# Order of VectorE work in the pairwise down projection: low-part split, running sums and PSUM evacuation

A Trainium2 kernel in raw Bass, reviewed for correctness before it was run.

## The reference

~~~python
import jax, jax.numpy as jnp
from jax import lax
import numpy as np
D_MODEL = 1024
BATCH = 1
SEQ = 512
DEPTH = 1
DEC_BATCH = 8
DEC_SEQ = 4
PAST_LEN = 4096
PAGE_SIZE = 128
MLA_HEADS = 8
QK_NOPE_DIM = 64
QK_ROPE_DIM = 32
V_HEAD_DIM = 64
Q_LORA_RANK = 384
KV_LORA_RANK = 256
KV_CACHE_DIM = KV_LORA_RANK + QK_ROPE_DIM
ROPE_THETA = 10000.0
MLA_SCALE = (QK_NOPE_DIM + QK_ROPE_DIM) ** -0.5
Q_BLOCK = 128
LRU_WIDTH = D_MODEL // 2
LRU_BLOCKS = 8
LRU_BLOCK_DIM = LRU_WIDTH // LRU_BLOCKS
LRU_C = 8.0
CONV_WIDTH = 4
MIX_OUT = MLA_HEADS * V_HEAD_DIM + LRU_WIDTH
IN_PROJ_DIM = Q_LORA_RANK + KV_LORA_RANK + QK_ROPE_DIM + 2 * LRU_WIDTH
IN_SPLITS = (Q_LORA_RANK, Q_LORA_RANK + KV_LORA_RANK, Q_LORA_RANK + KV_LORA_RANK + QK_ROPE_DIM,
             Q_LORA_RANK + KV_LORA_RANK + QK_ROPE_DIM + LRU_WIDTH)
N_MEM = 256
MEM_HEADS = 4
MEM_HEAD_DIM = D_MODEL // MEM_HEADS
D_FF = 4 * D_MODEL
EPS = 1e-6
F32 = jnp.float32
kernel_name = "hybrid_mla_rglru_memory_decode_step"
def rmsnorm(x, g):
    xf = x.astype(F32)
    y = xf * lax.rsqrt(jnp.mean(xf * xf, axis=-1, keepdims=True) + EPS)
    return (y * g.astype(F32)).astype(x.dtype)
def rope_angles(pos):
    inv = ROPE_THETA ** (-jnp.arange(0, QK_ROPE_DIM, 2, dtype=F32) / QK_ROPE_DIM)
    ang = pos.astype(F32)[:, None] * inv[None, :]
    return jnp.cos(ang), jnp.sin(ang)
def apply_rope(x, cos, sin):
    x1, x2 = jnp.split(x.astype(F32), 2, axis=-1)
    return jnp.concatenate([x1 * cos - x2 * sin, x1 * sin + x2 * cos], axis=-1).astype(x.dtype)
def mixer_in(h, pos, lp):
    B, S = h.shape[:2]
    z = h @ lp["w_in"]
    q_lat, kv_lat, k_rope, lru_x, lru_gate = jnp.split(z, IN_SPLITS, axis=-1)
    cos, sin = rope_angles(pos)
    q = (rmsnorm(q_lat, lp["q_norm_g"]) @ lp["w_q_up"]).reshape(B, S, MLA_HEADS, QK_NOPE_DIM + QK_ROPE_DIM)
    q_nope = q[..., :QK_NOPE_DIM]
    q_rope = apply_rope(q[..., QK_NOPE_DIM:], cos[:, None, :], sin[:, None, :])
    rows = jnp.concatenate([rmsnorm(kv_lat, lp["kv_norm_g"]), apply_rope(k_rope, cos, sin)], axis=-1)
    return q_nope, q_rope, rows, lru_x, lru_gate
def mla_prompt(q_nope, q_rope, rows, lp):
    B, S = rows.shape[:2]
    c, kr = rows[..., :KV_LORA_RANK], rows[..., KV_LORA_RANK:]
    k_nope = jnp.einsum('bsc,chd->bshd', c, lp["w_uk"])
    v = jnp.einsum('bsc,chd->bshd', c, lp["w_uv"])
    nb = S // Q_BLOCK
    qn = q_nope.reshape(B, nb, Q_BLOCK, MLA_HEADS, QK_NOPE_DIM).transpose(1, 0, 2, 3, 4)
    qr = q_rope.reshape(B, nb, Q_BLOCK, MLA_HEADS, QK_ROPE_DIM).transpose(1, 0, 2, 3, 4)
    kpos = jnp.arange(S)
    def block(args):
        i, qn_b, qr_b = args
        s = (jnp.einsum('bqhd,bkhd->bhqk', qn_b, k_nope) + jnp.einsum('bqhr,bkr->bhqk', qr_b, kr)).astype(F32) * MLA_SCALE
        qpos = i * Q_BLOCK + jnp.arange(Q_BLOCK)
        s = jnp.where(kpos[None, :] <= qpos[:, None], s, -jnp.inf)
        p = jax.nn.softmax(s, axis=-1).astype(v.dtype)
        return jnp.einsum('bhqk,bkhd->bqhd', p, v)
    o = lax.map(block, (jnp.arange(nb), qn, qr))
    return o.transpose(1, 0, 2, 3, 4).reshape(B, S, MLA_HEADS * V_HEAD_DIM)
def mla_sample(q_nope, q_rope, new_rows, cache_l, page_table, lp):
    Bd, T = new_rows.shape[:2]
    past = cache_l[page_table].reshape(Bd, -1, KV_CACHE_DIM)
    q_lat = jnp.einsum('bthd,chd->bthc', q_nope, lp["w_uk"])
    pc, pr = past[..., :KV_LORA_RANK], past[..., KV_LORA_RANK:]
    nc, nr = new_rows[..., :KV_LORA_RANK], new_rows[..., KV_LORA_RANK:]
    s_past = jnp.einsum('bthc,bkc->bhtk', q_lat, pc) + jnp.einsum('bthr,bkr->bhtk', q_rope, pr)
    s_new = jnp.einsum('bthc,bkc->bhtk', q_lat, nc) + jnp.einsum('bthr,bkr->bhtk', q_rope, nr)
    s_new = jnp.where(jnp.tril(jnp.ones((T, T), dtype=bool)), s_new.astype(F32), -jnp.inf)
    s = jnp.concatenate([s_past.astype(F32), s_new], axis=-1) * MLA_SCALE
    p = jax.nn.softmax(s, axis=-1).astype(new_rows.dtype)
    n_past = past.shape[1]
    ctx = jnp.einsum('bhtk,bkc->bthc', p[..., :n_past], pc) + jnp.einsum('bhtk,bkc->bthc', p[..., n_past:], nc)
    o = jnp.einsum('bthc,chd->bthd', ctx, lp["w_uv"])
    return o.reshape(Bd, T, MLA_HEADS * V_HEAD_DIM)
def causal_conv(x, buf, w, b):
    T = x.shape[1]
    xp = jnp.concatenate([buf.astype(x.dtype), x], axis=1)
    y = b + sum(xp[:, j:j + T] * w[j] for j in range(CONV_WIDTH))
    return y, xp[:, -(CONV_WIDTH - 1):]
def rg_lru(x, h0, lp):
    B, T, _ = x.shape
    xb = x.reshape(B, T, LRU_BLOCKS, LRU_BLOCK_DIM)
    r = jax.nn.sigmoid(jnp.einsum('btnd,nde->btne', xb, lp["lru_w_a"]).reshape(B, T, LRU_WIDTH) + lp["lru_b_a"])
    i = jax.nn.sigmoid(jnp.einsum('btnd,nde->btne', xb, lp["lru_w_x"]).reshape(B, T, LRU_WIDTH) + lp["lru_b_x"])
    log_a = -LRU_C * r.astype(F32) * jax.nn.softplus(-lp["lru_lambda"].astype(F32))
    a = jnp.exp(log_a)
    u = (x * i).astype(F32) * jnp.sqrt(-jnp.expm1(2.0 * log_a))
    def step(h, au):
        a_t, u_t = au
        h = a_t * h + u_t
        return h, h
    hT, hs = lax.scan(step, h0.astype(F32), (a.transpose(1, 0, 2), u.transpose(1, 0, 2)))
    return hs.transpose(1, 0, 2).astype(x.dtype), hT.astype(x.dtype)
def recurrent_branch(lru_x, lru_gate, conv_buf, h0, lp):
    xc, new_buf = causal_conv(lru_x, conv_buf, lp["conv_w"], lp["conv_b"])
    y, hT = rg_lru(xc, h0, lp)
    return y * jax.nn.gelu(lru_gate), hT, new_buf
def mixer_out(attn, rec, lp):
    return jnp.concatenate([attn, rec], axis=-1) @ lp["w_out"]
def mem_kv(mem, lp):
    B = mem.shape[0]
    m = rmsnorm(mem, lp["mem_norm_g"])
    k = (m @ lp["w_mem_k"]).reshape(B, N_MEM, MEM_HEADS, MEM_HEAD_DIM)
    v = (m @ lp["w_mem_v"]).reshape(B, N_MEM, MEM_HEADS, MEM_HEAD_DIM)
    return k, v
def mem_attend(h, k, v, lp):
    B, S = h.shape[:2]
    q = (h @ lp["w_mem_q"]).reshape(B, S, MEM_HEADS, MEM_HEAD_DIM)
    s = jnp.einsum('bshd,bmhd->bhsm', q, k).astype(F32) * (MEM_HEAD_DIM ** -0.5)
    p = jax.nn.softmax(s, axis=-1).astype(v.dtype)
    o = jnp.einsum('bhsm,bmhd->bshd', p, v).reshape(B, S, D_MODEL)
    return o @ lp["w_mem_o"]
def sq_relu_mlp(h, lp):
    return jnp.square(jax.nn.relu(h @ lp["w_up"])) @ lp["w_down"]
def setup_inputs(seed: int = 0) -> dict:
    key = jax.random.key(seed)
    ks = iter(jax.random.split(key, 64))
    def nrm(shape, scale):
        return jax.random.normal(next(ks), shape, F32) * scale
    def gain(shape):
        return 1.0 + 0.02 * jax.random.normal(next(ks), shape, F32)
    n_pages = PAST_LEN // PAGE_SIZE
    n_used = DEC_BATCH * n_pages
    n_pool = n_used + n_used // 4
    x_prompt = nrm((BATCH, SEQ, D_MODEL), 1.0)
    x_sample = nrm((DEC_BATCH, DEC_SEQ, D_MODEL), 1.0)
    cache_mla = nrm((DEPTH, n_pool, PAGE_SIZE, KV_CACHE_DIM), 1.0)
    cache_mem_k = nrm((DEPTH, DEC_BATCH, N_MEM, MEM_HEADS, MEM_HEAD_DIM), 1.0)
    cache_mem_v = nrm((DEPTH, DEC_BATCH, N_MEM, MEM_HEADS, MEM_HEAD_DIM), 1.0)
    state_lru_h = nrm((DEPTH, DEC_BATCH, LRU_WIDTH), 0.5)
    state_conv = nrm((DEPTH, DEC_BATCH, CONV_WIDTH - 1, LRU_WIDTH), 1.0)
    page_table = jax.random.permutation(next(ks), n_pool)[:n_used].reshape(DEC_BATCH, n_pages).astype(jnp.int32)
    mem_prompt = nrm((BATCH, N_MEM, D_MODEL), 1.0)
    a0 = jax.random.uniform(next(ks), (DEPTH, LRU_WIDTH), F32, 0.9, 0.999)
    base = a0 ** (1.0 / LRU_C)
    lru_lambda = jnp.log(base) - jnp.log1p(-base)
    return {
        "x_prompt": x_prompt,
        "x_sample": x_sample,
        "cache_mla": cache_mla,
        "cache_mem_k": cache_mem_k,
        "cache_mem_v": cache_mem_v,
        "state_lru_h": state_lru_h,
        "state_conv": state_conv,
        "page_table": page_table,
        "mem_prompt": mem_prompt,
        "norm_mix_g": gain((DEPTH, D_MODEL)),
        "w_in": nrm((DEPTH, D_MODEL, IN_PROJ_DIM), D_MODEL ** -0.5),
        "q_norm_g": gain((DEPTH, Q_LORA_RANK)),
        "w_q_up": nrm((DEPTH, Q_LORA_RANK, MLA_HEADS * (QK_NOPE_DIM + QK_ROPE_DIM)), Q_LORA_RANK ** -0.5),
        "kv_norm_g": gain((DEPTH, KV_LORA_RANK)),
        "w_uk": nrm((DEPTH, KV_LORA_RANK, MLA_HEADS, QK_NOPE_DIM), KV_LORA_RANK ** -0.5),
        "w_uv": nrm((DEPTH, KV_LORA_RANK, MLA_HEADS, V_HEAD_DIM), KV_LORA_RANK ** -0.5),
        "conv_w": nrm((DEPTH, CONV_WIDTH, LRU_WIDTH), CONV_WIDTH ** -0.5),
        "conv_b": nrm((DEPTH, LRU_WIDTH), 0.01),
        "lru_w_a": nrm((DEPTH, LRU_BLOCKS, LRU_BLOCK_DIM, LRU_BLOCK_DIM), LRU_BLOCK_DIM ** -0.5),
        "lru_b_a": nrm((DEPTH, LRU_WIDTH), 0.01),
        "lru_w_x": nrm((DEPTH, LRU_BLOCKS, LRU_BLOCK_DIM, LRU_BLOCK_DIM), LRU_BLOCK_DIM ** -0.5),
        "lru_b_x": nrm((DEPTH, LRU_WIDTH), 0.01),
        "lru_lambda": lru_lambda,
        "w_out": nrm((DEPTH, MIX_OUT, D_MODEL), MIX_OUT ** -0.5),
        "norm_mem_g": gain((DEPTH, D_MODEL)),
        "mem_norm_g": gain((DEPTH, D_MODEL)),
        "w_mem_q": nrm((DEPTH, D_MODEL, D_MODEL), D_MODEL ** -0.5),
        "w_mem_k": nrm((DEPTH, D_MODEL, D_MODEL), D_MODEL ** -0.5),
        "w_mem_v": nrm((DEPTH, D_MODEL, D_MODEL), D_MODEL ** -0.5),
        "w_mem_o": nrm((DEPTH, D_MODEL, D_MODEL), D_MODEL ** -0.5),
        "norm_mlp_g": gain((DEPTH, D_MODEL)),
        "w_up": nrm((DEPTH, D_MODEL, D_FF), D_MODEL ** -0.5),
        "w_down": nrm((DEPTH, D_FF, D_MODEL), D_FF ** -0.5),
        "final_norm_g": gain((D_MODEL,)),
    }
def reference(x_prompt, x_sample, cache_mla, cache_mem_k, cache_mem_v, state_lru_h, state_conv, page_table,
              mem_prompt, norm_mix_g, w_in, q_norm_g, w_q_up, kv_norm_g, w_uk, w_uv, conv_w, conv_b,
              lru_w_a, lru_b_a, lru_w_x, lru_b_x, lru_lambda, w_out, norm_mem_g, mem_norm_g,
              w_mem_q, w_mem_k, w_mem_v, w_mem_o, norm_mlp_g, w_up, w_down, final_norm_g):
    xp, xs = x_prompt, x_sample
    B, S = xp.shape[:2]
    Bd, T = xs.shape[:2]
    pos_p = jnp.arange(S)
    pos_s = PAST_LEN + jnp.arange(T)
    rows_p, rows_s, memk_p, memv_p, h_p, h_s, conv_p, conv_s = [], [], [], [], [], [], [], []
    for l in range(DEPTH):
        lp = dict(w_in=w_in[l], q_norm_g=q_norm_g[l], w_q_up=w_q_up[l], kv_norm_g=kv_norm_g[l],
                  w_uk=w_uk[l], w_uv=w_uv[l], conv_w=conv_w[l], conv_b=conv_b[l],
                  lru_w_a=lru_w_a[l], lru_b_a=lru_b_a[l], lru_w_x=lru_w_x[l], lru_b_x=lru_b_x[l],
                  lru_lambda=lru_lambda[l], w_out=w_out[l], mem_norm_g=mem_norm_g[l],
                  w_mem_q=w_mem_q[l], w_mem_k=w_mem_k[l], w_mem_v=w_mem_v[l], w_mem_o=w_mem_o[l],
                  w_up=w_up[l], w_down=w_down[l])
        h = rmsnorm(xp, norm_mix_g[l])
        qn, qr, rows, lx, lg = mixer_in(h, pos_p, lp)
        attn = mla_prompt(qn, qr, rows, lp)
        rec, hT, cbuf = recurrent_branch(lx, lg, jnp.zeros((B, CONV_WIDTH - 1, LRU_WIDTH), xp.dtype),
                                         jnp.zeros((B, LRU_WIDTH), xp.dtype), lp)
        xp = xp + mixer_out(attn, rec, lp)
        mk, mv = mem_kv(mem_prompt, lp)
        xp = xp + mem_attend(rmsnorm(xp, norm_mem_g[l]), mk, mv, lp)
        xp = xp + sq_relu_mlp(rmsnorm(xp, norm_mlp_g[l]), lp)
        rows_p.append(rows); memk_p.append(mk); memv_p.append(mv); h_p.append(hT); conv_p.append(cbuf)
        h = rmsnorm(xs, norm_mix_g[l])
        qn, qr, rows, lx, lg = mixer_in(h, pos_s, lp)
        attn = mla_sample(qn, qr, rows, cache_mla[l], page_table, lp)
        rec, hT, cbuf = recurrent_branch(lx, lg, state_conv[l], state_lru_h[l], lp)
        xs = xs + mixer_out(attn, rec, lp)
        xs = xs + mem_attend(rmsnorm(xs, norm_mem_g[l]), cache_mem_k[l], cache_mem_v[l], lp)
        xs = xs + sq_relu_mlp(rmsnorm(xs, norm_mlp_g[l]), lp)
        rows_s.append(rows); h_s.append(hT); conv_s.append(cbuf)
    y_prompt = rmsnorm(xp, final_norm_g)
    y_sample = rmsnorm(xs, final_norm_g)
    return (y_prompt, y_sample, jnp.stack(rows_p), jnp.stack(rows_s), jnp.stack(memk_p), jnp.stack(memv_p),
            jnp.stack(h_p), jnp.stack(h_s), jnp.stack(conv_p), jnp.stack(conv_s))
_drawn_inputs = setup_inputs
def setup_inputs(seed=0):
    import zlib
    import numpy as np
    out = dict(_drawn_inputs(seed))
    spreads = {}
    factors = {'cache_mla': 2.934,
     'norm_mix_g': 2.912,
     'q_norm_g': 8.0,
     'kv_norm_g': 3.076,
     'lru_b_a': 8.0,
     'lru_b_x': 8.0,
     'norm_mem_g': 8.0,
     'mem_norm_g': 2.804,
     'norm_mlp_g': 3.118,
     'final_norm_g': 2.842}
    for name, (base, spread) in spreads.items():
        noise = np.random.default_rng([zlib.crc32(name.encode()), seed]).standard_normal(out[name].shape)
        drawn = base * np.exp(spread * noise) if base else spread * noise
        out[name] = __import__('jax').numpy.asarray(drawn.astype(out[name].dtype))
    for name, factor in factors.items():
        out[name] = (out[name] * factor).astype(out[name].dtype)
    return out
~~~

## The kernel before

This version passed the check below.

Parts that the change does not touch are left out, as marked.

~~~python
import concourse.bass as bass
from concourse import mybir
from contextlib import ExitStack
F32 = mybir.dt.float32
F32R = mybir.dt.float32r
I32 = mybir.dt.int32
U32 = mybir.dt.uint32
ALU = mybir.AluOpType
ACT = mybir.ActivationFunctionType
AX = mybir.AxisListType.X
D, TP, BD, TD = 1024, 512, 8, 4
TS = BD * TD
T = TP + TS
HALF = T // 2
KD = D // 128
PAGES, PAGE, POOL = 32, 128, 320
H, DN, DR, DV = 8, 64, 32, 64
QR, CR = 384, 256
ROW = CR + DR
LW = 512
NW = LW // 128
NIN = QR + CR + DR + 2 * LW
M, MH, MD = 256, 4, 256
FF = 4096
GROUPS = 4
EPS = 1e-6
MLA_SCALE = float((DN + DR) ** -0.5)
MEM_SCALE = float(MD ** -0.5)
A_N = 4 * H
NH = 2 * BD
# ... lines 31 to 38 left out
NVEC = _n
U_IN, U_MK, U_MV, U_QU, U_UV, U_UK = 0, 14, 22, 30, 36, 37
U_OUT, U_MQ, U_MO, U_MLP = 38, 46, 54, 62
T_IN, T_MK, T_MV, T_QU, T_UV, T_UK = 0, 14, 22, 30, 36, 40
T_OUT, T_MQ, T_MO, T_MLP = 44, 52, 60, 68
IN_COLS = [QR + CR + DR + 128 * i for i in range(4)] + [384, 512, 576, 0, 128, 256] \
    + [QR + CR + DR + LW + 128 * i for i in range(4)]
I_LX, I_C, I_KR, I_Q, I_GATE = 0, 4, 6, 7, 10
NORMS = [("c", 2), ("q", 3)]
NORM_BASE = [sum(k for _, k in NORMS[:i]) for i in range(len(NORMS))]
PAIRS = 4
PRODUCTS = ("A11_B11", "S1_R1", "S3_R3", "A12_B21", "S2_R2", "A22_R4", "S4_B22")
BANK_OF = (0, 2, 3, 0, 1, 3, 2)
POOL_LOW = (0, 2, 3, 5)
DVE_LOW = (1, 4, 6)
REST_0, HALF_0, HI_0 = 128, 17, 32
ORDER = (2, 3, 1, 0)
# ... lines 56 to 63 left out
def build(nc, x_prompt, x_sample, cache_mla, cache_mem_k, cache_mem_v, state_lru_h, state_conv, page_table,
# ... lines 65 to 71 left out
    with ctx:
        def sem(name):
            return ctx.enter_context(nc.semaphore(name))
# ... lines 75 to 85 left out
        XT = keep("XT", [128, KD, T])
# ... lines 87 to 205 left out
        XG = at("XG", [128, KD, T], F32, M0)
# ... lines 207 to 217 left out
        gps = ctx.enter_context(nc.psum_tensor("gps", [128, 4, 512], F32))
        aux = ctx.enter_context(nc.psum_tensor("aux", [128, 4, 512], F32))
# ... lines 220 to 283 left out
        Y_BANKS = (((aux, 0), (aux, 1)), ((gps, 2), (aux, 2)), ((gps, 0), (aux, 3)), ((gps, 1), (aux, 0)),
                   ((gps, 2), (aux, 1)))
        Y_ORDER = [(0, 0), (1, 0), (2, 0), (3, 0), (0, 1), (1, 1), (2, 1), (3, 1), (4, 0), (4, 1)]
# ... lines 287 to 451 left out
        def _(pool):
# ... lines 453 to 482 left out
            def gather(n):
                nc.gpsimd.indirect_dma_start(
                    pg[n % 4][:, :, :].rearrange("p k d -> p (k d)"), None, rows_of_pages,
                    bass.IndirectOffsetOnAxis(ap=idx[:, n:n + 1], axis=0)).then_inc(page_in[n % 4], 16)
            def pair_low(q, i):
                pool.wait_ge(pair_hi, HI_0 + 7 * q + i + 1)
                nc.gpsimd.tensor_tensor(pw_lo[:, i, :], block_of(q, i), pw_hi[:, i, :].bitcast(F32), ALU.subtract
# ... lines 490 to 519 left out
            for u in range(U_MLP + 8 * GROUPS):
# ... lines 521 to 553 left out
                if u >= U_MLP:
# ... lines 555 to 558 left out
                    if j == 4:
                        pair_low(4 * g, 0)
                        pair_sum_of(4 * g, 2)
                    if j == 5:
                        pair_low(4 * g, 2)
                        pair_low(4 * g, 3)
                    if j == 6:
                        pair_sum_of(4 * g, 3)
                        pair_low(4 * g, 5)
                    if (g and j == 1) or (g == GROUPS - 1 and j == 7):
                        for q in range(4 * (g - (j == 1)) + 1, 4 * (g - (j == 1)) + 4):
                            for i in POOL_LOW:
                                pair_low(q, i)
                                if q > 13 and i in (2, 5):
                                    gather_last(2 * (q - 14) + (i == 5))
# ... lines 574 to 580 left out
        def _(pe):
# ... lines 582 to 593 left out
            T_PARTS = (slice(0, HALF), slice(HALF, T))
# ... lines 595 to 792 left out
            T_BANK = (gps[:, 1, :], aux[:, 3, :])
            O_BANK = (gps[:, 3, :], gps[:, 0, :])
            W_BANK = gps[:, 2, :]
# ... lines 796 to 1220 left out
        def _(act):
# ... lines 1222 to 1464 left out
            T_BANK = (gps[:, 1, :], aux[:, 3, :])
# ... lines 1466 to 1613 left out
            HIGH_AFTER = {1: (0, 1, 2, 3), 3: (4, 5), 5: (6,)}
# ... lines 1615 to 1649 left out
        def _(dve):
# ... lines 1651 to 1656 left out
            V = nc.vector
# ... lines 1658 to 1815 left out
            R = slice(64, 96)
# ... lines 1817 to 1919 left out
                    V.tensor_scalar(pb[m % 4][:, 0:w], pb[m % 4][:, 0:w], sm[:, 1, m:m + 1], None, ALU.mult
                                    ).then_inc(at_p, 1)
                if n == 2:
                    turned_uk(2)
                    turned_uk(3)
                if 18 <= n <= 33:
                    absorbed(n)
                m = n - 8
                if m >= 0 and m % 8 == 7:
                    j = m // 8
                    dve.wait_ge(at_hi, j + 1)
                    V.tensor_tensor(act_lo[:, j, 0:TP], gps[:, 3 - 3 * (j % 2), :], act_hi[:, j, 0:TP].bitcast(F32),
                                    ALU.subtract).then_inc(at_lo, 1)
            def turned(n):
                for k in range(8 * n + 1, 8 * n + 8, 2):
                    dve.wait_ge(g_T, k + 1)
                    i = k % 8
                    V.tensor_copy(cT[:, i // 4, 512 * (i % 4):512 * (i % 4) + 512], gps[:, (k + 1) % 4, :]).then_inc(g_td, 1)
            def rope_turned(n):
                dve.wait_ge(page_in[n % 4], 16 * (n // 4) + 16)
                V.transpose(ropT[:, :, :], pg[n % 4][:, :, CR:ROW]).then_inc(g_rope, 1)
            dve.wait_ge(at_pv, 2 * H)
            rope_turned(0)
            turned(0)
            dve.wait_ge(new_pe, 2)
            V.tensor_copy(pnT[:, :], aux[0:32, 3, 0:256]).then_inc(new_dve, 1)
            dve.wait_ge(new_pe, 3)
            V.tensor_copy(ctxn[:, :], aux[:, 2, :]).then_inc(new_dve, 1)
            for n in range(NH):
                dve.wait_ge(g_S, n + 1)
                step(V.tensor_reduce(sl[:, 0, n % 2, n // 2:n // 2 + 1], aux[:, 1 + n % 2, :], AX, ALU.max))
                V.tensor_scalar(nm[:, n:n + 1], sl[:, 0, n % 2, n // 2:n // 2 + 1], -1.0, None, ALU.mult
                                ).then_inc(g_max, 1)
                if n < NH - 1:
                    rope_turned(n + 1)
                    turned(n + 1)
                dve.wait_ge(g_PT, n + 1)
                if n >= 1:
                    dve.wait_ge(g_V, n)
                V.tensor_copy(pTs[:, :], aux[:, 0, :]).then_inc(g_pe, 1)
            dve.wait_ge(fold_pe, 1)
            step(V.tensor_copy(ml[:, :, 0:8, :].rearrange("p m a b -> p m (a b)").rearrange("p m (j n) -> p j m n", j=4),
                               aux[0:32, 1, 0:128].rearrange("p (j m n) -> p j m n", j=4, m=2)))
            step(V.tensor_copy(ml[:, :, 8, :].rearrange("p m (g b) -> p m g b", g=2),
                               aux[0:32, 1, 128:144].rearrange("p (b m g) -> p m g b", b=4, m=2)))
            step(V.tensor_reduce(mx[:, :], ml[:, 0, :, :].rearrange("p a b -> p b a"), AX, ALU.max))
            V.tensor_tensor(wt[:, :, :], ml[:, 0, :, :], mx[:, :].unsqueeze(1).to_broadcast([32, 9, BD]), ALU.subtract
                            ).then_inc(fold_dve, 1)
            dve.wait_ge(fold_act, 1)
            step(V.tensor_tensor(ml[:, 0, :, :], wt[:, :, :], ml[:, 1, :, :], ALU.mult))
            step(V.tensor_reduce(mx[:, :], ml[:, 0, :, :].rearrange("p a b -> p b a"), AX, ALU.add))
            step(V.reciprocal(mx[:, :], mx[:, :]))
            V.tensor_tensor(wt[:, :, :], wt[:, :, :], mx[:, :].unsqueeze(1).to_broadcast([32, 9, BD]), ALU.mult
                            ).then_inc(fold_dve, 1)
            dve.wait_ge(fold_pe, 2)
            step(V.tensor_copy(wq[:, :], aux[:, 3, 0:18]))
            V.tensor_tensor(wd[:, :, :], pick[:, :].unsqueeze(1).to_broadcast([128, 16, 32]),
                            wq[:, 0:16].unsqueeze(2).to_broadcast([128, 16, 32]), ALU.mult).then_inc(fold_dve, 1)
            for g in range(2):
                dve.wait_ge(fold_pe, g + 3)
                V.scalar_tensor_tensor(out=fin[:, g, :], in0=ctxn[:, 256 * g:256 * g + 256], scalar=wq[:, 16 + g:17 + g],
                                       in1=aux[:, 2 - g, 0:256], op0=ALU.mult, op1=ALU.add).then_inc(fold_dve, 1)
            dve.wait_ge(fold_pe, 5)
            V.tensor_copy(ctxa[:, :, :, :].rearrange("p c b q -> p (c b q)"), aux[:, 0, :]).then_inc(fold_dve, 1)
            dve.wait_ge(fold_act, 2)
            V.tensor_tensor(act_lo[:, 0:4, TP:T], aux[:, 3, 0:4 * TS].rearrange("p (k n) -> p k n", k=4),
                            act_hi[:, 0:4, TP:T].bitcast(F32), ALU.subtract).then_inc(fold_dve, 1)
            def residual(t, k):
                dve.wait_ge(tile_done, t + 1)
                x = halves(XT[:, k, :])
                step(V.tensor_tensor(x, gps[:, 2 * (t % 2):2 * (t % 2) + 2, 0:HALF], x, ALU.add))
                dve.sem_inc(tile_free[t % 2], 1)
            def gather_square(j, k):
                dve.wait_ge(nx_sq, 5 + 8 * (j - 1) + k + 1)
                if k >= 2:
                    dve.wait_ge(nx_acc, 7 * (j - 1) + k - 1)
                if k:
                    V.tensor_tensor(acc[:, :], acc[:, :], sqb[j > 1][:, k % 2, :], ALU.add).then_inc(nx_acc, 1)
            def raw_norm(j, t0, gain):
                for i in range(KD):
                    residual(t0 + i, i)
                    dve.sem_inc(res_ok, 1)
                    raw_lo(h2_lo[:, i, :], h2_hi[:, i, :], i, gain, 8 * j + i + 1)
                    gather_square(j, i)
                dve.wait_ge(nx_ps, j + 1)
                step(V.tensor_scalar(halves(rsn[:, :]), aux[:, 0:2, 0:HALF], 1.0 / D, EPS, ALU.mult, ALU.add))
                V.reciprocal(rsn[:, :], rsn[:, :]).then_inc(nx_var, 1)
                dve.wait_ge(nx_rt, j + 1)
            raw_norm(1, T_OUT, "norm_mem_g")
            for i in range(8):
                t = T_MQ + i
                dve.wait_ge(tile_done, t + 1)
                step(V.tensor_tensor(halves(qm[:, i, :]), gps[:, 2 * (t % 2):2 * (t % 2) + 2, 0:HALF],
                                     halves(rsn[:, :]), ALU.mult))
                dve.sem_inc(tile_free[t % 2], 1)
            dve.wait_ge(ks_zero, 1)
            V.tensor_copy(zq[:, :, :].rearrange("p o (b x) -> p o b x", b=BD)[:, :, :, 0:TD],
                          qm[:, :, TP:T].rearrange("p o (b t) -> p o b t", b=BD)).then_inc(ks_q, 1)
            for n in range(1, BD * MH, 2):
                dve.wait_ge(ks_T, n + 1)
                if n >= 8:
                    dve.wait_ge(ks_S, n // 4 - 1)
                V.tensor_copy(kcT[:, n % 8, :, :], gps[:, n % 4, :].rearrange("p (a n) -> p a n", a=4)
                              ).then_inc(ks_ed, 1)
            dve.wait_ge(ks_S, BD)
            step(V.tensor_reduce(sst[:, 0:1], aux[:, 3, 0:M], AX, ALU.max))
            V.tensor_scalar(sst[:, 1:2], sst[:, 0:1], -MEM_SCALE, None, ALU.mult).then_inc(ks_max, 1)
            def row_max(n):
                dve.wait_ge(at_s, A_N + n + 1)
                step(V.tensor_reduce(msm[:, 2, n:n + 1], aux[:, n % 2, 0:M], AX, ALU.max))
                V.tensor_scalar(msm[:, 0, n:n + 1], msm[:, 2, n:n + 1], -MEM_SCALE, None, ALU.mult).then_inc(at_nm, 1)
            row_max(0)
            dve.wait_ge(ks_exp, 1)
            step(V.reciprocal(sst[:, 3:4], sst[:, 2:3]))
            V.tensor_scalar(sps[:, :], sps[:, :], sst[:, 3:4], None, ALU.mult).then_inc(ks_p, 1)
            for n in range(4 * MH + 3):
                if 1 <= n < 4 * MH:
                    row_max(n)
                if n == 1:
                    dve.wait_ge(ks_pT, 1)
                    V.tensor_copy(zq[:, :, :].rearrange("p o (b x) -> p o b x", b=BD)[:, :, :, 0:TD],
                                  aux[:, 2, 0:256].rearrange("p (o b t) -> p o b t", o=8, b=BD)).then_inc(ks_z, 1)
                m = n - 1
                if 0 <= m < 4 * MH:
                    dve.wait_ge(at_exp, A_N + m + 1)
                    step(V.reciprocal(msm[:, 1, m:m + 1], msm[:, 1, m:m + 1]))
                    V.tensor_scalar(mp[:, m % 2, :], mp[:, m % 2, :], msm[:, 1, m:m + 1], None, ALU.mult
                                    ).then_inc(at_p, 1)
                if n == 4 * MH + 2:
                    dve.wait_ge(ks_hi, 1)
                    V.tensor_tensor(act_lo[:, :, TP:T].rearrange("p (h e) n -> p e h n", e=2),
                                    aux[:, 1, 0:256].rearrange("p (e h n) -> p e h n", e=2, h=MH),
                                    act_hi[:, :, TP:T].bitcast(F32).rearrange("p (h e) n -> p e h n", e=2), ALU.subtract
                                    ).then_inc(ks_lo, 1)
                m = n - 3
                if m >= 0 and m % 4 == 3:
                    for o in (2 * (m // 4), 2 * (m // 4) + 1):
                        dve.wait_ge(at_hi, 4 + o + 1)
                        V.tensor_tensor(act_lo[:, o, 0:TP], gps[:, o % 4, :], act_hi[:, o, 0:TP].bitcast(F32),
                                        ALU.subtract).then_inc(at_lo, 1)
            raw_norm(2, T_MO, "norm_mlp_g")
            def pair_sums(q, n):
                raw = praw[q % 2]
                if n == 0:
                    dve.wait_ge(pair_raw[q % 2], REST_0 + 32 * (q // 2 + 1))
                    if q:
                        dve.wait_ge(pair_lo_d, 3 * q)
                    V.tensor_tensor(s_sum[:, :], raw[:, 1, 0, :], raw[:, 1, 1, :], ALU.add).then_inc(pair_sum, 1)
                elif n == 1:
                    dve.wait_ge(pair_sum, 4 * q + 1)
                    V.tensor_tensor(raw[:, 1, 0, :], raw[:, 0, 0, :], raw[:, 1, 0, :], ALU.add).then_inc(pair_sum, 1)
                elif n == 2:
                    dve.wait_ge(pair_sum, 4 * q + 2)
                    dve.wait_ge(pair_lo_p, HALF_0 + 4 * q + 1)
                    V.tensor_tensor(raw[:, 0, 0, :], s_sum[:, :], raw[:, 0, 0, :], ALU.add).then_inc(pair_sum, 1)
                else:
                    dve.wait_ge(pair_sum, 4 * q + 3)
                    dve.wait_ge(pair_lo_p, HALF_0 + 4 * q + 3)
                    V.tensor_tensor(raw[:, 0, 1, :], raw[:, 0, 0, :], raw[:, 0, 1, :], ALU.add).then_inc(pair_sum, 1)
            def pair_low(q, i):
                dve.wait_ge(pair_hi, HI_0 + 7 * q + i + 1)
                V.tensor_tensor(pw_lo[:, i, :], block_of(q, i), pw_hi[:, i, :].bitcast(F32), ALU.subtract
                                ).then_inc(pair_lo_d, 1)
            def up_tile(n):
                j, t = n % 8, T_MLP + n
                dve.wait_ge(tile_done, t + 1)
                if n >= 2:
                    dve.wait_ge(mlp_sq, n - 1)
                V.scalar_tensor_tensor(out=halves(mr[:, n % 2, :]), in0=gps[:, 2 * (t % 2):2 * (t % 2) + 2, 0:HALF],
                                       scalar=0.0, in1=halves(rsn[:, :]), op0=ALU.max, op1=ALU.mult
                                       ).then_inc(mlp_r, 1)
                dve.wait_ge(mlp_r, n + 1)
                dve.sem_inc(tile_free[t % 2], 1)
                dve.wait_ge(mlp_hi, 2 * n + 1)
                x = squared(n)
                if j < 4:
                    V.tensor_tensor(r1[:, j, :], x[:, 0, :], b12[:, j, :], ALU.subtract).then_inc(mlp_mix, 1)
                    dve.wait_ge(mlp_mix, n + 1)
                    V.tensor_tensor(act_lo[:, j, low], x[:, 0, :], act_hi[:, j, low].bitcast(F32), ALU.subtract
                                    ).then_inc(mlp_lo, 1)
                    dve.wait_ge(mlp_hi, 2 * n + 2)
                    V.tensor_tensor(act_lo[:, j, high], r1[:, j, :], act_hi[:, j, high].bitcast(F32), ALU.subtract
                                    ).then_inc(mlp_lo, 1)
                else:
                    V.tensor_tensor(rx[:, HALF:2 * HALF], b12[:, j - 4, :], x[:, 1, :], ALU.subtract)
                    step(V.scalar_tensor_tensor(out=rx[:, 0:HALF], in0=r1[:, j - 4, :], scalar=-1.0, in1=x[:, 1, :],
                                                op0=ALU.mult, op1=ALU.subtract))
                    V.tensor_tensor(rx[:, 2 * HALF:3 * HALF], x[:, 0, :], rx[:, 0:HALF], ALU.add).then_inc(mlp_mix, 1)
                    V.tensor_tensor(halves(act_lo[:, j, :]), x, halves(act_hi[:, j, :].bitcast(F32)), ALU.subtract
                                    ).then_inc(mlp_lo, 1)
                    dve.wait_ge(mlp_hi, 2 * n + 2)
                    V.tensor_tensor(rx_lo[:, j - 4, :], rx[:, :], rx_hi[:, j - 4, :].bitcast(F32), ALU.subtract
                                    ).then_inc(mlp_lo, 1)
            def down_pair(q):
                g, p = divmod(q, PAIRS)
                out = (gps, aux)[p % 2]
                last, ahead = g == GROUPS - 1, p < PAIRS - 1
                x21, x22 = XT[:, 2 * p, low], XT[:, 2 * p, high]
                x11, x12 = XT[:, 2 * p + 1, low], XT[:, 2 * p + 1, high]
                a, b, c, d = (out[:, z, 0:HALF] for z in range(4))
                if p:
                    pair_low(q, 6)
                dve.wait_ge(pair_ps, 7 * q + 2)
                V.tensor_tensor(x22, x22, c, ALU.subtract).then_inc(pair_ev, 1)
                if ahead:
                    pair_sums(q + 1, 0)
                    if p:
                        pair_sums(q + 1, 1)
                dve.wait_ge(pair_ps, 7 * q + 3)
                dve.wait_ge(pair_ev, 7 * q + 1)
                V.tensor_tensor(x22, d, x22, ALU.add).then_inc(pair_ev, 1)
                if ahead:
                    if p == 0:
                        pair_sums(q + 1, 1)
                    pair_low(q + 1, 1)
                dve.wait_ge(pair_ps, 7 * q + 4)
                V.tensor_tensor(x11, a, x11, ALU.add).then_inc(pair_ev, 1)
                if ahead:
                    pair_sums(q + 1, 2)
                dve.wait_ge(pair_ps, 7 * q + 5)
                dve.wait_ge(pair_cp, q + 1)
                V.tensor_tensor(b, b, p1s[q % 2][:, :], ALU.add).then_inc(pair_ev, 1)
                dve.wait_ge(pair_ev, 7 * q + 4)
                V.tensor_tensor(x22, x22, b, ALU.subtract)
                V.tensor_tensor(x21, x21, b, ALU.subtract)
                V.tensor_tensor(x12, b, x12, ALU.add).then_inc(pair_ev, 1)
                if ahead:
                    pair_sums(q + 1, 3)
                dve.wait_ge(pair_ps, 7 * q + 6)
                dve.wait_ge(pair_ev, 7 * q + 5)
                V.tensor_tensor(x21, d, x21, ALU.add).then_inc(pair_ev, 1)
                if last:
                    dve.wait_ge(pair_ev, 7 * q + 6)
                    dve.sem_inc(res_ok, 1)
                if ahead:
                    pair_low(q + 1, 4)
                dve.wait_ge(pair_ps, 7 * q + 7)
                V.tensor_tensor(x12, c, x12, ALU.add).then_inc(pair_ev, 1)
                if last:
                    dve.wait_ge(pair_ev, 7 * q + 7)
                    dve.sem_inc(res_ok, 1)
            for g in range(GROUPS):
                for j in range(8):
                    up_tile(8 * g + j)
                    if j == 2:
                        pair_low(4 * g, 1)
                    if j == 4:
                        pair_low(4 * g, 4)
                    if j == 6:
                        pair_low(4 * g, 6)
                for p in range(PAIRS):
                    down_pair(4 * g + p)
            dve.wait_ge(nx_ps, 4)
            step(V.tensor_scalar(rsx[:, 0:4], gps[:, 3, 0:4], 1.0 / D, EPS, ALU.mult, ALU.add))
            V.tensor_scalar(rsx[0:TS, 4:5], gps[0:TS, 3, 4:5], 1.0 / D, EPS, ALU.mult, ALU.add).then_inc(nx_var, 1)
            dve.wait_ge(nx_rt, 4)
            V.reciprocal(rsx[:, 0:5], rsx[:, 0:5]).then_inc(nx_var, 1)
            dve.wait_ge(nx_var, 8)
            for i in range(5):
                n = 128 if i < 4 else TS
                dve.wait_ge(y_T, Y_ORDER.index((i, 1)) + 1)
                V.tensor_scalar(yn[0:n, i, 512:1024], y_bank(i, 1)[0:n, :], rsx[0:n, i:i + 1], None, ALU.mult
                                ).then_inc(y_d, 1)
_INS = ["x_prompt", "x_sample", "cache_mla", "cache_mem_k", "cache_mem_v", "state_lru_h", "state_conv", "page_table",
        "mem_prompt", "norm_mix_g", "w_in", "q_norm_g", "w_q_up", "kv_norm_g", "w_uk", "w_uv", "conv_w", "conv_b",
        "lru_w_a", "lru_b_a", "lru_w_x", "lru_b_x", "lru_lambda", "w_out", "norm_mem_g", "mem_norm_g",
        "w_mem_q", "w_mem_k", "w_mem_v", "w_mem_o", "norm_mlp_g", "w_up", "w_down", "final_norm_g"]
_OUTS = [(1, TP, D), (BD, TD, D), (1, 1, TP, ROW), (1, BD, TD, ROW), (1, 1, M, MH, MD), (1, 1, M, MH, MD),
         (1, 1, LW), (1, BD, LW), (1, 1, 3, LW), (1, BD, 3, LW)]
def tables():
    import numpy as np
    f = np.float32
    pos = np.concatenate([np.arange(TP), np.tile(PAGES * PAGE + np.arange(TD), BD)]).astype(f)
    inv = (f(10000.0) ** (-np.arange(0, DR, 2).astype(f) / f(DR))).astype(f)
    ang = (pos[None, :] * inv[:, None]).astype(f)
    cos = np.concatenate([np.cos(ang)] * 2).astype(f)
    sin = np.concatenate([np.sin(ang)] * 2).astype(f)
    swap = np.zeros((DR, DR), f)
    for i in range(DR // 2):
        swap[DR // 2 + i, i] = -1.0
        swap[i, DR // 2 + i] = 1.0
    causal = np.where(np.arange(128)[None, :] <= np.arange(128)[:, None], 0.0, -1e30).astype(f)
    key, b, t = np.arange(TS)[:, None, None], np.arange(BD)[None, :, None], (np.arange(32) % TD)[None, None, :]
    new = np.where((key // TD == b) & (key % TD <= t), 0.0, -1e30).astype(f)
    return {"ident": np.eye(128, dtype=f), "cos": cos, "sin": sin, "swap": swap, "causal": causal, "new": new}
def kernel(**inputs):
    import numpy as _np
    import concourse.bacc as _bacc
    from concourse import mybir as _mybir
    from concourse.bass_utils import run_bass_kernel_spmd as _run
    nc = _bacc.Bacc("TRN2", target_bir_lowering=False, num_devices=1)
    arrays, args = {}, []
    given = {name: inputs[name] for name in _INS}
    given.update(tables())
    for name, value in given.items():
        a = _np.ascontiguousarray(value)
        arrays[f"in_{name}_dram"] = a
        args.append(nc.dram_tensor(f"in_{name}_dram", a.shape, _mybir.dt.from_np(a.dtype), kind="ExternalInput").ap())
    for i, shape in enumerate(_OUTS):
        args.append(nc.dram_tensor(f"out_{i}_dram", shape, _mybir.dt.float32, kind="ExternalOutput").ap())
    build(nc, *args)
    r = _run(nc, [arrays], core_ids=[0])
    return tuple(r.results[0][f"out_{i}_dram"] for i in range(len(_OUTS)))
~~~

## The change

In the down-projection pairs, VectorE alternates between evacuating PSUM products into the residual and preparing weight operands. This version issues the low-part split of block 6 later in `down_pair`, after the first two evacuations into `x22`. Block 6 feeds the last of the seven products, so the split can wait while the early products' banks are drained and the next pair's sums begin. The aim is to take VectorE work off the path that holds up TensorE.

~~~diff
--- before.py
+++ after.py
@@ -2116,10 +2116,8 @@
                 last, ahead = g == GROUPS - 1, p < PAIRS - 1
                 x21, x22 = XT[:, 2 * p, low], XT[:, 2 * p, high]
                 x11, x12 = XT[:, 2 * p + 1, low], XT[:, 2 * p + 1, high]
                 a, b, c, d = (out[:, z, 0:HALF] for z in range(4))
-                if p:
-                    pair_low(q, 6)
                 dve.wait_ge(pair_ps, 7 * q + 2)
                 V.tensor_tensor(x22, x22, c, ALU.subtract).then_inc(pair_ev, 1)
                 if ahead:
                     pair_sums(q + 1, 0)
@@ -2127,8 +2125,10 @@
                         pair_sums(q + 1, 1)
                 dve.wait_ge(pair_ps, 7 * q + 3)
                 dve.wait_ge(pair_ev, 7 * q + 1)
                 V.tensor_tensor(x22, d, x22, ALU.add).then_inc(pair_ev, 1)
+                if p:
+                    pair_low(q, 6)
                 if ahead:
                     if p == 0:
                         pair_sums(q + 1, 1)
                     pair_low(q + 1, 1)
~~~

## The check

The check is the build for the chip, then a run in the instruction-level simulator with its race detector on. The run must end, and the outputs must be finite and agree with the reference within bounds. The ways it can end:

A. it passes
B. a data race: two accesses to the same memory (SBUF, PSUM or DRAM) that nothing orders, a PSUM bank conflict among them
C. a semaphore race: a wait that different increments can meet, or an increment or clear that is not ordered with a wait and can change what the wait sees
D. deadlock or hang: instructions wait on each other for ever, whether the build finds the cycle, the simulator stops, or the run times out
E. NaN or inf turns up in an output or on the way
F. wrong values: finite, but they differ from the reference by more than the check allows
G. a read of memory that was never written or still holds another tile's data, or an access out of bounds
H. the build refuses the kernel: no space, an operand or instruction that the hardware rules do not allow, or a check of the builder such as low-precision accumulation
I. the chip stops the program with an error

## The review, before the run

**Where the semaphore is counted.** `pair_low(q, 6)` on VectorE ends in `.then_inc(pair_lo_d, 1)`. VectorE makes three such increments per pair, for `DVE_LOW = (1, 4, 6)`. After every split of pair q the count is 3(q+1). Nothing in the visible code carries an offset for this semaphore, unlike `HI_0`, `HALF_0` and `REST_0`. GpSimd's own splits appear to be counted by `pair_lo_p`, which is waited on at `HALF_0 + 4 * q + ...` with four splits per pair.

**Who waits on it in the moved region.** `pair_sums(q, 0)` contains `if q: dve.wait_ge(pair_lo_d, 3 * q)`. It protects `s_sum`, which is overwritten for the new pair. `down_pair(q)` calls `pair_sums(q + 1, 0)`, so the wait there is for 3(q+1). That count includes block 6 of pair q.

**Trace, g = 0.**
- q = 0, p = 0: the up tiles issue `pair_low(0, 1)`, `pair_low(0, 4)` and `pair_low(0, 6)`, so the count is 3. `pair_sums(1, 0)` waits for 3 and passes. Later in this pair, `pair_low(1, 1)` and `pair_low(1, 4)` bring the count to 5.
- q = 1, p = 1, before the change: `pair_low(1, 6)` ran first, the count was 6, and `pair_sums(2, 0)` waited for 6 and passed with no slack.
- q = 1, p = 1, after the change: VectorE waits for `pair_ps` at 9 and subtracts bank c from `x22`. It then enters `pair_sums(2, 0)` and waits for `pair_lo_d >= 6`. The count is 5. The sixth increment belongs to `pair_low(1, 6)`, which now stands further down the same in-order VectorE stream, after `V.tensor_tensor(x22, d, x22, ALU.add)`.

VectorE therefore waits on an instruction behind itself. No other visible engine raises `pair_lo_d`. TensorE's last product of pair 1 needs `pw_lo[:, 6, :]` and cannot help. The same cycle would occur wherever both `p` and `ahead` hold, at p = 1 and p = 2 in each of the four groups. The run stops at the first, q = 1.

**Could the wait be already satisfied?** That needs an earlier count on `pair_lo_d` from code not shown. A base count would make `3 * q` useless as a guard, while the reused semaphores in this section name their bases. This is the only escape, and it is unlikely.

**Other points.**
- p = 0 is unchanged, because its three splits come from the up tiles at j = 2, 4 and 6.
- p = 3 has `ahead` false, so it calls no `pair_sums`, and the later split alone would be harmless there.
- Increment order stays 1, 4, 6 within a pair. Block 6 of q still precedes `pair_low(q + 1, 1)`, so TensorE's thresholds would keep their meaning.
- `pair_low(q, 6)` still waits on `pair_hi` at `HI_0 + 7 * q + 7`, so `pw_hi` slot 6 is ready before it is read.
- The next pair's sums use `praw[(q + 1) % 2]`, the other raw buffer. Only `s_sum` is shared. It looks like the operand of an earlier block, so moving block 6 creates no evident overwrite.
- Bank use is unchanged: evacuations still follow `pair_ps` at 7q+2 and 7q+3. The `x22` read-after-write is still covered by `dve.wait_ge(pair_ev, 7 * q + 1)`.
- Shapes, dtypes and arithmetic are the same, so neither the builder nor numerics has a new reason to object.

**Least trusted place.** `dve.wait_ge(pair_lo_d, 3 * q)` in `pair_sums`, reached from `pair_sums(q + 1, 0)` ahead of the moved split. The data need may be only an earlier block's split, but the threshold asks for all three. A correct move would also lower that threshold, or place the split before `pair_sums(q + 1, 0)`.

Chances: A 3%, B 1%, C 1%, D 94%, E 0%, F 0.5%, G 0.3%, H 0.2%, I 0%.

Forecast: D.

## The result

The version deadlocked.

~~~text
DeadlockException: Deadlock detected!
simulate(): machine quiescent with 38 timeline(s) still parked — deadlock:
  core 0 I-1066: parked on SemWait { wait: SyncWait { sync_type: semaphore, id: 117, ant_name: Some("w_hi"), wait_mode: sem_ge_imm, wait_value: Some(49), wait_reg: None }, receive_overhead_ns: 35 }
  core 0 I-1068: parked on DeviceAcquire { device: Engine { engine: Pool, component: WAIT_STAGE }, role: OTHER, parts: DeviceParts { mask: 65535, mode: 0 } }
  core 0 I-1070: parked on DeviceAcquire { device: Engine { engine: Pool, component: WAIT_STAGE }, role: OTHER, parts: DeviceParts { mask: 65535, mode: 0 } }
  core 0 I-1072: parked on DeviceAcquire { device: Engine { engine: Pool, component: WAIT_STAGE }, role: OTHER, parts: DeviceParts { mask: 65535, mode: 0 } }
  core 0 I-1074: parked on DeviceAcquire { device: Engine { engine: Pool, component: WAIT_STAGE }, role: OTHER, parts: DeviceParts { mask: 65535, mode: 0 } }
  core 0 I-1076: parked on DeviceAcquire { device: Engine { engine: Pool, component: WAIT_STAGE }, role: OTHER, parts: DeviceParts { mask: 65535, mode: 0 } }
  core 0 I-1078: parked on DeviceAcquire { device: Engine { engine: Pool, component: WAIT_STAGE }, role: OTHER, parts: DeviceParts { mask: 65535, mode: 0 } }
  core 0 I-1080: parked on DeviceAcquire { device: Engine { engine: Pool, component: WAIT_STAGE }, role: OTHER, parts: DeviceParts { mask: 65535, mode: 0 } }
  core 0 I-11060: parked on SemWait { wait: SyncWait { sync_type: semaphore, id: 247, ant_name: Some("pair_sum"), wait_mode: sem_ge_imm, wait_value: Some(9), wait_reg: None }, receive_overhead_ns: 4 }
  core 0 I-13125: parked on SemWait { wait: SyncWait { sync_type: semaphore, id: 248, ant_name: Some("pair_lo_d"), wait_mode: sem_ge_imm, wait_value: Some(6), wait_reg: None }, receive_overhead_ns: 7 }
  core 0 I-13127: parked on DeviceAcquire { device: Engine { engine: DVE, component: WAIT_STAGE }, role: OTHER, parts: DeviceParts { mask: 65535, mode: 0 } }
  core 0 I-13129: parked on DeviceAcquire { device: Engine { engine: DVE, component: WAIT_STAGE }, role: OTHER, parts: DeviceParts { mask: 65535, mode: 0 } }
  core 0 I-482: parked on SemWait { wait: SyncWait { sync_type: semaphore, id: 248, ant_name: Some("pair_lo_d"), wait_mode: sem_ge_imm, wait_value: Some(6), wait_reg: None }, receive_overhead_ns: 0 }
  core 0 I-7145: parked on DeviceAcquire { device: Engine { engine: PE, component: WAIT_STAGE }, role: OTHER, parts: DeviceParts { mask: 65535, mode: 0 } }
[cut]
~~~

## The repair

A later version passed the same check. Against the failing version:

~~~diff
--- before.py
+++ after.py
@@ -2057,19 +2057,19 @@
                         dve.wait_ge(at_hi, 4 + o + 1)
                         V.tensor_tensor(act_lo[:, o, 0:TP], gps[:, o % 4, :], act_hi[:, o, 0:TP].bitcast(F32),
                                         ALU.subtract).then_inc(at_lo, 1)
             raw_norm(2, T_MO, "norm_mlp_g")
             def pair_sums(q, n):
                 raw = praw[q % 2]
                 if n == 0:
                     dve.wait_ge(pair_raw[q % 2], REST_0 + 32 * (q // 2 + 1))
                     if q:
-                        dve.wait_ge(pair_lo_d, 3 * q)
+                        dve.wait_ge(pair_lo_d, 3 * q - 2)
                     V.tensor_tensor(s_sum[:, :], raw[:, 1, 0, :], raw[:, 1, 1, :], ALU.add).then_inc(pair_sum, 1)
                 elif n == 1:
                     dve.wait_ge(pair_sum, 4 * q + 1)
                     V.tensor_tensor(raw[:, 1, 0, :], raw[:, 0, 0, :], raw[:, 1, 0, :], ALU.add).then_inc(pair_sum, 1)
                 elif n == 2:
                     dve.wait_ge(pair_sum, 4 * q + 2)
                     dve.wait_ge(pair_lo_p, HALF_0 + 4 * q + 1)
                     V.tensor_tensor(raw[:, 0, 0, :], s_sum[:, :], raw[:, 0, 0, :], ALU.add).then_inc(pair_sum, 1)
                 else:
~~~

## Why

**Code order.** Waiter and holder are both in the VectorE stream, inside `down_pair(q)`. The waiter comes first. After `dve.wait_ge(pair_ps, 7 * q + 2)` and the first subtraction into `x22`, the code calls `pair_sums(q + 1, 0)`, which in the failing version contains `dve.wait_ge(pair_lo_d, 3 * q)`. With argument q + 1 that asks for 3(q + 1). The holder comes later, after `V.tensor_tensor(x22, d, x22, ALU.add).then_inc(pair_ev, 1)`. It is the moved `pair_low(q, 6)`, whose subtraction ends in `.then_inc(pair_lo_d, 1)`.

**Arithmetic.** VectorE increments `pair_lo_d` three times per pair, for blocks 1, 4 and 6.
- Pair 0 gets its three during the up tiles, at `j == 2`, `j == 4` and `j == 6`. The count is 3, so `pair_sums(1, 0)` passes.
- `down_pair(0)` then issues `pair_low(1, 1)` and `pair_low(1, 4)`. The count is 5.
- In `down_pair(1)`, `pair_sums(2, 0)` asks for 6. The sixth increment belongs to `pair_low(1, 6)`, further down the same stream.

VectorE waits for an instruction behind itself. Before the change the split stood at the head of `down_pair`, so the sixth increment was already issued.

**The tool text.** I-13125 is parked on `pair_lo_d` with `wait_value: Some(6)`, and I-13127 and I-13129 are queued for the DVE wait stage. I-482 is parked on the same semaphore and value. I-11060 is parked on `pair_sum` at 9, which is 4 · 2 + 1. By the numbering in `pair_sums` that is the increment `pair_sums(2, 0)` would give, so this waiter sits behind the same block. The Pool and PE entries are consistent with other engines backing up.

**The repair.** One line changes: `dve.wait_ge(pair_lo_d, 3 * q - 2)`. For q = 2 it asks for 4, which is block 1 of pair 1, already issued in `down_pair(0)`. In general 3q − 2 = 3(q − 1) + 1, the first VectorE split of the previous pair. At p = 1 and p = 2 the count reaches 3q + 2 against a need of 3q + 1, both in terms of the current pair q, so this wait no longer points forward. The moved `pair_low(q, 6)` is kept.

**Cure or silence.** The wait guards `s_sum`, which the next line overwrites. Among VectorE's splits, one increment is enough if block 1 is the only one that reads `s_sum`; the sum at `n == 2` reads it too, and on VectorE `pair_sums(q, 3)` waits for that sum through `pair_sum`. The name `S1_R1` fits that, but `block_of` is left out. The repaired version passed with the race detector on, which supports a cure. Had block 4 or 6 read `s_sum`, the new order could have raced or given wrong values. Putting the split back at the head of `down_pair`, ahead of `pair_sums(q + 1, 0)`, would also remove the cycle; that order is the earlier version, which passed.

**Not settled.** The log does not print the value of `pair_lo_d`. It does not say which engine holds I-482 or I-11060, or exactly how the `w_hi` wait at 49 follows from the stall. The list is also cut.

## On a chip

It would hang on a chip too: the Trainium skill's page "PSUM — Partial Sum Buffer" calls the VectorE queue strict FIFO, and "Debugging Trainium Hangs" lists an unsatisfiable set of semaphore waits as a cause of hangs. By the code, the sixth increment lies behind the wait that needs it, so the run would end in an execution timeout; this was not run on a chip.

## The review in hindsight

The review was right in both letter and cause. The deciding step was to follow the moved split to its semaphore, expand `3 * q` for the caller's argument q + 1, and count increments in issue order: "The count is 5. The sixth increment belongs to `pair_low(1, 6)`, which now stands further down the same in-order VectorE stream". The log shows the value it predicted, 6 on `pair_lo_d`.

It also judged unlikely the one escape it saw, a hidden base count on `pair_lo_d`, noting that the reused semaphores in this section name their bases. It named two cures, a lower threshold or a split placed ahead of `pair_sums(q + 1, 0)`, and the repair took the first. It gave no number for the threshold. The one chosen, 3q − 2, fits its own remark that `s_sum` looks like the operand of an earlier block. No real flaw shows.

## What to carry to other kernels

When an instruction that increments a counting semaphore is moved later in an in-order engine stream, list every wait on that semaphore that it now crosses, including waits inside helper functions called with another index. Recount the increments issued ahead of each such wait with real numbers. A threshold that counts all of a group's work may ask for more than the data needs; when the order changes, check which accesses to the guarded data it must still cover before lowering it, and run the race check again, since a lower threshold guards less.
